# A change to a kernel

A Trainium2 kernel in Tile. Each change is traced through the code before it is run; then its result is given, and at the end why.

## The inputs

From the reference program:

~~~python
D_MODEL = 1024
BATCH = 1
SEQ = 256
DEPTH = 2
GRID_W = 64
CTX_LEN = 256
HEAD_DIM = 64
Q_BLOCK = 128
ROPE_THETA = 10000.0
EPS = 1e-6
N_EVEN = (DEPTH + 1) // 2
N_ODD = DEPTH // 2
A_WIDTH = D_MODEL // 2
A_GROUPS = A_WIDTH // HEAD_DIM
CHUNK = 128
B_HEADS = D_MODEL // (4 * HEAD_DIM)
B_WIDTH = B_HEADS * 2 * HEAD_DIM
E_SPLITS = (A_WIDTH, 2 * A_WIDTH, 2 * A_WIDTH + B_WIDTH, 2 * A_WIDTH + 2 * B_WIDTH)
E_IN = 2 * A_WIDTH + 3 * B_WIDTH
C_HEADS = (D_MODEL // 2) // HEAD_DIM
C_KV_HEADS = 2
C_GROUP = C_HEADS // C_KV_HEADS
C_WIDTH = C_HEADS * HEAD_DIM
C_KV_WIDTH = C_KV_HEADS * HEAD_DIM
D_WIDTH = D_MODEL // 2
D_BLOCKS = D_WIDTH // HEAD_DIM
CONV_W = 4
LRU_C = 8.0
O_SPLITS = (C_WIDTH, C_WIDTH + C_KV_WIDTH, C_WIDTH + 2 * C_KV_WIDTH, C_WIDTH + 2 * C_KV_WIDTH + D_WIDTH)
O_IN = C_WIDTH + 2 * C_KV_WIDTH + 2 * D_WIDTH
FFN_DIM = 2816
N_EXPERTS = 8
TOP_K = 2
kernel_name = 'hybrid_diffusion_gmlp_diffattn_gqa_rglru_moe'
~~~

The reference program's inputs, by name, type and shape:

~~~text
x: float32 [1, 256, 1024]
c: float32 [1, 1024]
ctx: float32 [1, 256, 1024]
c_ctx: float32 [1024]
w_mod: float32 [2, 1024, 6144]
b_mod: float32 [2, 6144]
norm_mix_g: float32 [2, 1024]
norm_ffn_g: float32 [2, 1024]
w_out: float32 [2, 1024, 1024]
e_w_in: float32 [1, 1024, 2560]
a_norm_g: float32 [1, 512]
a_ws: float32 [1, 8, 128, 128]
a_bs: float32 [1, 8, 128]
b_qnorm_g: float32 [1, 64]
b_knorm_g: float32 [1, 64]
b_lq1: float32 [1, 64]
b_lk1: float32 [1, 64]
b_lq2: float32 [1, 64]
b_lk2: float32 [1, 64]
b_subln_g: float32 [1, 128]
ffn_w1: float32 [1, 1024, 2816]
ffn_w3: float32 [1, 1024, 2816]
ffn_w2: float32 [1, 2816, 1024]
o_w_in: float32 [1, 1024, 1792]
c_qnorm_g: float32 [1, 64]
c_knorm_g: float32 [1, 64]
d_conv_w: float32 [1, 4, 512]
d_conv_b: float32 [1, 512]
d_wa: float32 [1, 2, 8, 64, 64]
d_ba: float32 [1, 2, 512]
d_wx: float32 [1, 2, 8, 64, 64]
d_bx: float32 [1, 2, 512]
d_lambda: float32 [1, 2, 512]
router_w: float32 [1, 1024, 8]
router_b: float32 [1, 8]
moe_w1: float32 [1, 8, 1024, 2816]
moe_w3: float32 [1, 8, 1024, 2816]
moe_w2: float32 [1, 8, 2816, 1024]
~~~

## The kernel

This version passes the check below. Parts that the changes do not touch are left out, as marked.

~~~python
# ... lines 1 to 4 stand in the diff
import concourse.bass as bass
import concourse.tile as tile
from concourse import mybir
from concourse.bass_utils import run_bass_kernel_spmd
F32 = mybir.dt.float32
F32R = mybir.dt.float32r
I32 = mybir.dt.int32
AF = mybir.ActivationFunctionType
# ... lines 13 to 16 left out
D = 1024
T = 256
FF = 2816
NE = 8
EPS = 1e-6
GRID_W = 64
# ... lines 23 to 37 stand in the diff
    cos = np.zeros((T, 64), np.float32)
    sin = np.zeros((T, 64), np.float32)
    for a, pos in enumerate((t // GRID_W, t % GRID_W)):
        ang = pos.astype(np.float32)[:, None] * freqs[None, :]
        for b, sgn in enumerate((1.0, -1.0)):
            o = a * 32 + b * 16
            cos[:, o:o + 16] = np.cos(ang)
            sin[:, o:o + 16] = sgn * np.sin(ang)
# ... lines 46 to 52 left out
    c[:, C_LOW:C_LOW + 64] = np.tril(np.ones((8, 8)), -1).reshape(1, 64)
    c[:, C_E:C_E + 8] = np.arange(8)
    c[:, C_CAP:C_CAP + 8] = np.array(CAPS) + 0.5
# ... lines 56 to 58 left out
def layout(inputs):
    a = {n: np.ascontiguousarray(np.asarray(v)) for n, v in inputs.items()}
    wr = a["router_w"][0].reshape(8, 128, NE).transpose(1, 0, 2).reshape(128, 64)
    vec = np.concatenate([a[n].reshape(-1, 128).T for n, _ in SMALL] + [wr], axis=1)
    brow = np.zeros((32, 512), np.float32)
    for q, (l, s) in enumerate(DEFERRED):
        for half in range(2):
            brow[q * 4 + half * 2:q * 4 + half * 2 + 2] = a["b_mod"][l, s * 1024 + half * 512:s * 1024 + half * 512 + 512]
    gone = [n for n, _ in SMALL if n != "norm_ffn_g"] + ["router_w"]
    return {**{n: v for n, v in a.items() if n not in gone}, "vec": np.ascontiguousarray(vec), "brow": brow, "cst": shape_constants()}
FILL = dict(
    k0=((0, 6),), v0=((0, 8),), va0=((0, 7),), ua0=((0, 9), (0, 4), (0, 5)), out0=(),
    ffn=((), ((0, 10),), ((0, 11),), ((1, 0), (1, 4)), ((1, 2), (1, 5)), ((1, 1), (1, 6)), ((1, 3), (1, 7)), ((1, 8), (1, 9)), ((1, 10), (1, 11))),
)
VEC = ((0, 9),)
DEFERRED = ((0, 2), (0, 5), (1, 2), (1, 3), (1, 4), (1, 5))
class Net:
    def __init__(self, tc, I, out):
        self.tc, self.nc, self.I, self.out = tc, tc.nc, I, out
# ... lines 78 to 83 stand in the diff
    def spawn(self, gen, delay=0):
        task = [delay, gen]
        self.tasks.append(task)
        if delay <= 0:
            self.advance(task)
# ... lines 89 to 93 left out
    def pump(self, n=1):
        for _ in range(n):
            for task in list(self.tasks):
                task[0] -= 1
                if task[0] <= 0:
                    self.advance(task)
    def drain(self):
        while self.tasks:
            self.pump()
    def pool(self, name, bufs=1, **k):
        return self.tc.tile_pool(name=name, bufs=bufs, reuse_waits="tile", **k)
    def ps(self, name="ps"):
        return self.pp.tile([128, 512], F32, tag="ps", name=name)
    def row(self, name="row", dt=F32):
        return self.rp.tile([128, 512], dt, tag="row", name=name)
    def split(self, hi, lo, src):
# ... lines 110 to 129 stand in the diff
            if w["raw"] is None:
                a, b = w["shape"]
                w["raw"] = self.wtile("raw", F32)[:, 0:a * b].rearrange("p (a b) -> p a b", a=a)
                for p0, p1, src in w["parts"]:
                    self.load = self.nc.sync.dma_start(w["raw"][p0:p1], src() if callable(src) else src)
            if w["split"] and splits > 0:
                splits -= 1
                if w["hl"] is None:
                    a, b = w["shape"]
                    hi, lo = (self.wtile(k, F32R)[:, 0:a * b].rearrange("p (a b) -> p a b", a=a) for k in ("whi", "wlo"))
                    nc, raw = self.nc, w["raw"]
                    nc.scalar.activation(hi, raw, AF.Copy)
                    n = 0 if self.share is None else int(self.share * b) // 32 * 32
                    nc.vector.tensor_tensor(lo[:, :, n:], raw[:, :, n:], hi[:, :, n:], op=ALU.subtract)
                    if n:
                        nc.gpsimd.tensor_tensor(lo[:, :, :n], raw[:, :, :n], hi[:, :, :n], op=ALU.subtract)
                    w["hl"] = (hi, lo)
    def W(self, key):
        w = self.plan[self.pos]
        assert w["key"] == key, (w["key"], key)
        self.ahead(None, 1 if w["split"] else 0)
        self.pos += 1
        self.last = w["raw"]
        return w["hl"] if w["split"] else w["raw"]
    def mm3(self, o, lh, ll, rh, rl, start, stop):
        mm = self.nc.tensor.matmul
        mm(o, lh, rh, start=start, stop=False)
        mm(o, lh, rl, start=False, stop=False)
        mm(o, ll, rh, start=False, stop=stop)
    def powm(self, out, ss, n):
        g = self.nc.gpsimd
        g.tensor_scalar(out, ss, 1.0 / n, EPS, op0=ALU.mult, op1=ALU.add)
        g.tensor_tensor(out, out, self.mhalf[:, 0:out.shape[-1]] if len(out.shape) == 2 else self.mhalf, op=ALU.pow)
    def setup(self):
        nc, I, es = self.nc, self.I, self.es
# ... lines 165 to 170 stand in the diff
        cp = self.cp
        vec = cp.tile([128, I["vec"].shape[1]], F32, name="vec")
        nc.sync.dma_start(vec, I["vec"])
        self.ahead(2, 0)
        cst = cp.tile([128, C_N], F32, name="cst")
        nc.sync.dma_start(cst[:, 0:C_ID + 128], I["cst"][:, 0:C_ID + 128])
        self.cst = cst
        self.ident = cst[:, C_ID:C_ID + 128]
        X = self.xp.tile([128, 4, D], F32, name="X")
        self.X = X
        for b in range(4):
            nc.sync.dma_start(X[:, b], I["ctx" if b > 1 else "x"][0, (b % 2) * 128:(b % 2 + 1) * 128])
# ... lines 183 to 188 left out
        self.rows = ExitStack()
        self.rp = self.rows.enter_context(self.pool("rows", bufs=11, side="right"))
# ... lines 191 to 246 left out
    def setup0(self, p):
        nc, I, cp, cst = self.nc, self.I, self.cp, self.cst
# ... lines 249 to 264 left out
        for i, nm in enumerate(("b_lq1", "b_lk1", "b_lq2", "b_lk2")):
# ... lines 266 to 275 left out
    def plan_mod(self, *chunks):
        for l, ci in chunks:
            for h in range(2):
                src = self.I["w_mod"][l, h * 512:(h + 1) * 512, ci * 512:(ci + 1) * 512]
                self.plan_w(("mod", l, ci, h), src.rearrange("(k p) f -> p k f", p=128), (4, 512), False)
    def mod_chunk(self, l, ci, delay=1):
        nc, I = self.nc, self.I
        s, half = ci // 2, ci % 2
        ps = self.ps("pmod")
        for h in range(2):
            raw = self.W(("mod", l, ci, h))
            for k in range(4):
                nc.tensor.matmul(ps[k * 32:k * 32 + 32], self.cv[:, h * 4 + k], raw[:, k], start=h == 0, stop=h == 1,
                                 tile_position=(0, 32 * k))
# ... lines 290 to 316 left out
        nc.vector.tensor_tensor(out, out, b.unsqueeze(2).broadcast_to([128, 4, 2]), op=ALU.add)
        return
        yield
    def mod_vec(self, p, l, ci, delay):
        v = self.nc.vector
        s, half = ci // 2, ci % 2
        acc = [p.tile([128, 512], F32, tag="macc", name="macc", bufs=4) for _ in range(1 if l == 1 and s > 1 else 2)]
        for h in range(2):
            raw = self.W(("mod", l, ci, h))
# ... lines 326 to 363 left out
    def mod_wide(self, pool, l, s, js=(0,), out=None, col=None):
# ... lines 365 to 369 left out
        for j in js:
            G = pool.tile([128, D], F32, tag="ga", name="ga", bufs=len(js)) if out is None else out
            src = d.rearrange("(a j) f -> j a f", j=2)[j]
            nc.sync.dma_start(G.rearrange("p (a f) -> p a f", a=2), src.partition_broadcast(128))
            Gs.append(G)
        if col is not None:
            src = d.rearrange("(a j) (k p) -> j p a k", j=2, p=128)[0]
# ... lines 377 to 379 left out
    def rms(self, b, scratch):
        nc = self.nc
        ss = self.mp.tile([128, 2], F32, tag="ss", name="ss", bufs=8)
        rs = self.mp.tile([128, 1], F32, tag="rs", name="rs", bufs=8)
# ... lines 384 to 388 left out
    def rstd(self, b, out):
        rs = self.rms(b, out)
        for i, o in enumerate(out):
            self.nc.vector.tensor_scalar(o, self.X[:, b, i * 512:(i + 1) * 512], rs, None, op0=ALU.mult)
    def norm_T(self, l, which, b, xn, k4):
# ... lines 394 to 400 left out
        pt = self.ps("ptn")
        t = self.row("nt")
        for i in range(4):
            cs = slice(i * 128, (i + 1) * 128)
# ... lines 405 to 414 left out
    def norm_block(self, l, which, b, ready=None):
# ... lines 416 to 422 left out
    def until(self, cond):
        while not cond():
            self.pump()
    def plan_rows(self, key, wsrc, n):
        nk = 2048 // n
        for h in range(8 // nk):
            self.plan_w((key, h), wsrc[h * nk * 128:(h + 1) * nk * 128].rearrange("(k p) f -> p k f", p=128), (nk, n))
    def rows_half(self, key, h, ps, blocks, n, w=None):
        nk = 2048 // n
# ... lines 432 to 442 left out
        ps = [self.ps() for _ in blocks]
# ... lines 444 to 460 left out
    def head_norm_rope(self, ps, nh, tabs, b, perm=False):
        nc = self.nc
        W = nh * 64
        t1, qn = self.row("t1")[:, 0:W], self.row("qn")[:, 0:W]
        ss = self.mp.tile([128, 8], F32, tag="hss", name="hss", bufs=4)[:, 0:nh]
        rs = self.mp.tile([128, 8], F32, tag="hrs", name="hrs", bufs=4)[:, 0:nh]
        v3 = lambda a: a.rearrange("p (h d) -> p h d", d=64)
        nc.scalar.activation(t1, ps, AF.Square)
        nc.vector.tensor_reduce(ss, v3(t1), axis=AX.X, op=ALU.add)
# ... lines 470 to 493 left out
        nc.scalar.activation(out, ps, AF.Copy, scale=0.5)
# ... lines 495 to 498 left out
    def split_evac(self, hi, lo, ps):
        self.nc.scalar.activation(hi, ps, AF.Copy)
        self.nc.vector.tensor_tensor(lo, ps, hi, op=ALU.subtract)
# ... lines 502 to 508 left out
        order = [h * 4 + k for h in halves for k in range(4)]
# ... lines 510 to 515 left out
        def mm(kk, b, ps, w):
            bs = slice(b * 128, (b + 1) * 128)
            self.mm3(ps, yT[0][:, kk, bs], yT[1][:, kk, bs], w[0][:, kk % 4], w[1][:, kk % 4], kk == order[0], kk == order[-1])
        y_tile(order[0])
        y_tile(order[1])
        ps = [self.ps() for _ in blocks]
        for i, kk in enumerate(order):
# ... lines 523 to 554 left out
        nk = (4 - kb0) * 128
        Ps, ss = [], []
# ... lines 557 to 570 left out
        pt = self.ps("pt")
        for kb in range(nk // 128):
            nc.tensor.transpose(pt[:, kb * 128:(kb + 1) * 128], Ps[0][:, kb * 128:(kb + 1) * 128], self.ident)
        PT = self.row("PT")
# ... lines 575 to 588 left out
        nc.vector.tensor_tensor(v3(yb), v3(po), r4.unsqueeze(2).broadcast_to([128, 4, 128]), op=ALU.mult)
        nc.gpsimd.tensor_tensor(v3(yb), v3(yb), self.sub.unsqueeze(1).broadcast_to([128, 4, 128]), op=ALU.mult)
    def startup(self, mp):
        nc = self.nc
        X4 = range(4)
        with self.pool("start") as p:
# ... lines 595 to 597 left out
            def turn(b, xn):
                for k4 in range(2):
                    pt = self.ps("ptn")
                    for i in range(4):
                        nc.tensor.transpose(pt[:, i * 128:(i + 1) * 128], xn[k4][:, i * 128:(i + 1) * 128], self.ident)
                    dst = xT[:, k4 * 4:k4 * 4 + 4, b * 128:(b + 1) * 128]
                    src = pt.rearrange("p (k t) -> p k t", k=4)
                    if k4:
                        nc.vector.tensor_copy(dst, src)
                    else:
                        nc.scalar.activation(dst, src, AF.Copy)
# ... lines 609 to 633 left out
            self.drain()
# ... lines 635 to 638 left out
            self.drain()
# ... lines 640 to 645 left out
    def layer0_mixer(self):
# ... lines 647 to 651 left out
        ps = self.startup(p)
        with self.pool("mix0b") as p:
# ... lines 654 to 685 left out
                    po = self.ps("po")
# ... lines 687 to 695 left out
                ss = self.mp.tile([128, 1], F32, tag="ss", name="ss", bufs=8)
                rs = self.mp.tile([128, 1], F32, tag="rs", name="rs", bufs=8)
# ... lines 698 to 729 left out
            self.drain()
# ... lines 731 to 745 left out
    def plan_ffn(self):
        I = self.I
        last = FF // 256 - 1
# ... lines 749 to 766 left out
                gh = p.tile([128, 2, 512], F32R, tag="gh", name="gh", bufs=2)
                gl = p.tile([128, 2, 512], F32R, tag="gl", name="gl", bufs=2)
                ws = [self.W(("ffn_w1", c)), None]
                parts = (slice(0, 256), slice(256, 512)) if c == 0 else (slice(0, 512),)
                po = {(f, m): self.ps("ph") for f in range(2) for m in range(2)} if c == 0 else {}
# ... lines 772 to 780 left out
                                po[f, m] = self.ps("ph")
# ... lines 782 to 794 left out
            def down(cs, gs):
                ws = [self.W(("ffn_w2", c)) for c in cs]
                steps = [(g, w, f) for g, w in zip(gs, ws) for f in range(2)]
                for b2 in range(2):
                    py = {(b, n): self.ps("py") for b in (0, 1) for n in (0, 1)}
                    for i, ((gh, gl), w, f) in enumerate(steps):
                        for b in range(2):
                            bs = slice((b2 * 2 + b) * 128, (b2 * 2 + b + 1) * 128)
                            for n in range(2):
                                ns = slice(n * 512, (n + 1) * 512)
                                self.mm3(py[b, n], gh[:, f, bs], gl[:, f, bs], w[0][:, f, ns], w[1][:, f, ns], i == 0, i == len(steps) - 1)
                            self.pump()
                        if b2 == 0 and i == 0:
                            self.ahead()
                    for (b, n), o in py.items():
                        ns = slice(n * 512, (n + 1) * 512)
                        y, x = Y[:, b2 * 2 + b, ns], self.X[:, b2 * 2 + b, ns]
                        if cs[0] == 0:
                            nc.vector.tensor_copy(y, o)
                        elif cs[-1] < last:
                            nc.vector.tensor_tensor(y, y, o, op=ALU.add)
                        else:
                            t = self.row("res")
                            nc.vector.tensor_tensor(t, o, G[b2][:, ns], op=ALU.mult)
                            nc.vector.tensor_tensor(x, x, t, op=ALU.add)
                            if n == 1:
                                self.spawn(self.norm_block(1, 0, b2 * 2 + b, self.ready))
# ... lines 822 to 837 left out
        for m, dst in enumerate((rs, ivs)):
# ... lines 839 to 894 left out
            pt = self.ps("pt")
# ... lines 896 to 914 left out
        for nm, c0 in (("q", 0), ("kv", 512), ("xr", 1280), ("g", 768)):
# ... lines 916 to 921 left out
    def layer1_mixer(self, p, yr):
# ... lines 923 to 928 left out
        ready = self.ready
        with ExitStack() as es:
# ... lines 931 to 940 left out
            R = lp.tile([128, 4, 2, 512], F32, name="R")
            rs = [R[:, :, d] for d in range(2)]
# ... lines 943 to 980 left out
            def attention():
                while not all((n, b) in ready for n in "qk" for b in range(2 if n == "q" else 4)):
                    yield 1
                for b in range(2):
                    po = self.ps("po")
# ... lines 986 to 996 left out
            def xr_proj():
                for c in range(2):
                    hi, lo = self.W(("xr", c))
                    for f in range(2):
                        t = c * 2 + f
                        cs = slice(f * 128, (f + 1) * 128)
# ... lines 1003 to 1016 left out
            def gate_proj():
                for c in range(2):
                    hi, lo = self.W(("g", c))
                    for f in range(2):
                        cs = slice(f * 128, (f + 1) * 128)
# ... lines 1022 to 1036 left out
            self.drain()
    def moe_consts(self, p):
        nc, v = self.nc, self.nc.vector
        AB = p.tile([128, 2, 8], F32, name="AB")
        self.BA = p.tile([128, 2, D], F32, tag="xt", name="BA", bufs=1)
        for i in range(2):
            self.mod_wide(None, 1, 3 + i, out=self.BA[:, i], col=AB[:, i])
        for half in range(2):
            gr = self.row("gr")
            cs = slice(half * 512, (half + 1) * 512)
# ... lines 1047 to 1058 left out
        self.pl = {}
        self.ss = p.tile([128, 2, 2], F32, name="ssr")
# ... lines 1061 to 1064 left out
    def ranks(self, t, out, x, n):
        v = self.nc.vector
        m = x.shape[1]
        gt = t.tile([128, m, n, n], F32, tag=f"gt{n}", name=f"gt{n}")
# ... lines 1069 to 1071 left out
        v.tensor_tensor(gt, a, b, op=ALU.is_gt)
        v.tensor_tensor(eq, a, b, op=ALU.is_equal)
        v.tensor_tensor(eq, eq, low.unsqueeze(1).broadcast_to([128, m, n, n]), op=ALU.mult)
        v.tensor_tensor(gt, gt, eq, op=ALU.add)
        v.tensor_reduce(out, gt, axis=AX.X, op=ALU.add)
    def moe_norm(self, b, c):
        nc, v = self.nc, self.nc.vector
        cs = slice(c * 512, (c + 1) * 512)
# ... lines 1080 to 1082 left out
        if c:
            rs = self.mp.tile([128, 1], F32, tag="rs", name="rs", bufs=8)
# ... lines 1085 to 1087 left out
        pt = self.ps("pth")
# ... lines 1089 to 1095 left out
            self.pl[b] = self.ps("pl")
# ... lines 1097 to 1100 left out
        pl = self.pl[b][:, 0:8]
        for k in range(4):
            nc.tensor.matmul(pl, xT[:, k * 128:(k + 1) * 128], self.wrA[:, c * 4 + k], start=c + k == 0, stop=c * 4 + k == 7)
        if c:
# ... lines 1105 to 1107 left out
            last = v.tensor_scalar(self.V[:, 4 + b], rank[:, 0], 1.5, None, op0=ALU.is_lt)
# ... lines 1109 to 1112 left out
    def route(self, p, t, first):
        nc, v = self.nc, self.nc.vector
        cst = self.cst
# ... lines 1116 to 1126 left out
        self.slot = p.tile([128, 2, 8], F32, name="slot")
# ... lines 1128 to 1136 left out
        R = t.tile([128, 7, 7], F32, name="R")
        v.tensor_tensor(R, rk.broadcast_to([128, 7, 7]), cst[:, C_E:C_E + 7].unsqueeze(2).broadcast_to([128, 7, 7]), op=ALU.is_equal)
        def order(n, dst, src):
            VR = self.row("VR")[:, 0:n * 49].rearrange("p (n a b) -> p n a b", n=n, a=7)
            v.tensor_tensor(VR, src[:, :, 1:8].unsqueeze(2).broadcast_to([128, n, 7, 7]), R.unsqueeze(1).broadcast_to([128, n, 7, 7]), op=ALU.mult)
            v.tensor_copy(dst[:, :, 0:1], src[:, :, 0:1])
            v.tensor_reduce(dst[:, :, 1:8], VR, axis=AX.X, op=ALU.add)
        order(6, S[:, 0:6], V)
        over = t.tile([128, 8], F32, name="over")
        v.tensor_tensor(over, S[:, 1], cst[:, C_CAP:C_CAP + 8], op=ALU.is_gt)
# ... lines 1147 to 1150 left out
        v.tensor_reduce(over[:, 0:1], over, axis=AX.X, op=ALU.max)
        v.tensor_copy(ints[:, 16:17], over[:, 0:1])
        self.ints = ints
        slots(slice(1, 8), S)
        mx = t.tile([128, 2], F32, name="mx")
        b8 = lambda a: a.unsqueeze(2).broadcast_to([128, 2, 8])
        v.tensor_reduce(mx, lg, axis=AX.X, op=ALU.max)
        v.tensor_tensor(lg, lg, b8(mx), op=ALU.subtract)
        nc.scalar.activation(lg, lg, AF.Exp)
        v.tensor_tensor(lg, lg, sel, op=ALU.mult)
        v.tensor_reduce(mx, lg, axis=AX.X, op=ALU.add)
        v.reciprocal(mx, mx)
# ... lines 1163 to 1399 stand in the diff
            for b in range(2):
                nc.scalar.activation(self.hh[:, b], self.X[:, 2 + b], AF.Copy)
# ... lines 1402 to 1430 stand in the diff
        for m in range(2):
            for b in range(2):
                cs = slice(m * 512, (m + 1) * 512)
                self.nc.sync.dma_start(self.out[0, b * 128:(b + 1) * 128, cs], self.X[:, b, cs])
    def build(self):
# ... lines 1436 to 1441 left out
        self.plan.append(q1)
        for nm, c0 in (("k0", 1536), ("v0", 2048), ("va0", 512), ("ua0", 0)):
            self.plan_rows(nm, w[:, c0:c0 + 512], 512)
            self.plan_mod(*FILL[nm])
        self.plan_out(0, (1, 0))
        self.plan_mod(*FILL["out0"])
# ... lines 1448 to 1454 stand in the diff
            ya, yb = self.layer0_mixer()
            self.layer0_out(ya, yb)
        self.ffn0()
        with self.pool("yr", bufs=4) as yp:
            yr = [yp.tile([128, 512], F32, tag="row", name="yr") for _ in range(4)]
            self.share = None
            with self.pool("mix1") as p:
                self.layer1_mixer(p, yr)
            with self.pool("moea") as p, self.pool("ga1") as gp, self.pool("moew") as wx:
                self.pa = p
                self.rows.close()
# ... lines 1466 to 1472 stand in the diff
                    def y_tile(t):
                        if t < 4:
                            pt = self.ps()[:, 0:256]
                            for b in range(2):
                                nc.tensor.transpose(pt[:, b * 128:(b + 1) * 128], yr[b][:, t * 128:(t + 1) * 128], self.ident)
                            self.split_evac(yT[0][:, t], yT[1][:, t], pt)
                        else:
                            self.split(yT[0][:, t], yT[1][:, t], yr[t // 2][:, (t % 2) * 256:(t % 2 + 1) * 256])
                    self.out_proj(1, y_tile, yT, range(2), (1, 0), G, lambda b, c: self.spawn(self.moe_norm(b, c)))
                    self.drain()
                self.rows.close()
# ... lines 1484 to 1488 left out
def kernel(**inputs):
    arrs = layout(inputs)
    nc = bacc.Bacc("TRN2", target_bir_lowering=False, num_devices=1)
    I = {n: nc.dram_tensor(f"in_{n}_dram", a.shape, mybir.dt.from_np(a.dtype), kind="ExternalInput").ap() for n, a in arrs.items()}
    out = nc.dram_tensor("out_0_dram", (1, T, D), F32, kind="ExternalOutput").ap()
# ... lines 1494 to 1497 left out
~~~

## The check

Each version is built for the chip and then run in the instruction-level simulator with its race detector on. The run must end, and the outputs must be finite and agree with the reference within bounds. A version can fail by a data race, a semaphore race, a deadlock, NaN or inf, wrong values, a read of memory that it has not written, or a refusal by the build. The simulator fills memory that was never written with NaN and refuses most reads of bytes that still belong to an earlier tile. Tile gives a tile its slot at its first write; tiles of one tag take their slots in the order in which the code first writes them, while other ready work may be reordered; a deadlock over slots is found when the kernel is built. The race detector takes semaphore waits and drains, with what follows from them, as order. Queue order serves between TensorE's matmuls and transposes, except in the row-tile case below; on another engine it does not order a compute instruction's write after an earlier compute instruction's read, whatever the distance. It also counts as data races, when nothing orders them, two engines on one PSUM bank and 32-partition quadrant, reads included; two matmuls from different row tiles of one tiling mode into one bank and quadrant; and two Pool instructions in which different Q7 cores both read or both write the same 16 partitions, the cores being counted from each operand's start partition. A wait on an engine's compute instruction covers its earlier compute instructions. Most reads of SBUF or PSUM bytes last written under another tensor's name are refused, padding included.

## Change 1, to the kernel above

~~~diff
--- before.py
+++ after.py
@@ -1,4 +1,5 @@
 import math
+from collections import deque
 from contextlib import ExitStack, nullcontext
 import numpy as np
 import concourse.bacc as bacc
@@ -23,15 +24,24 @@
 LAM_INIT = 0.8 - 0.6 * math.exp(0.0)
 C_ID, C_TRI, C_IOTA, C_IOTA2, C_COS, C_SIN, C_Z, C_Z1, C_LOW, C_E, C_CAP = 0, 128, 256, 384, 512, 640, 768, 832, 896, 960, 968
 C_N = 976
-CAPS = (128, 192, 128, 128, 128, 64, 64, 64)
+GROUPS = (1, 5, 3, 3, 3, 2, 2, 2)
+CAPS = tuple(32 * g for g in GROUPS)
+BUNDLES = (
+    (((0, 0),) * 4,),
+    (tuple((1, g) for g in range(4)), ((1, 4), (2, 0), (2, 1), (2, 2))),
+    (((5, 0), (5, 1), (6, 0), (6, 1)),),
+    (((3, 0), (3, 1), (3, 2), (4, 0)), ((4, 1), (4, 2), (7, 0), (7, 1))),
+)
+LEFT = (7, 3, 5, 3, 1, 2, 1, 1)
+EXTRA = 6
+CHUNKS = ((0, 1024), (1024, 1024), (2048, 768))
 LRU_GROUPS = ((0, 1), (2, 3))
-STEPS = (0,) * 6 + (5, 5, 1, 5, 5, 1, 5, 5, 1, 6, 6, 1, 6, 6, 1, 7, 7, 1, 6) + (2,) * 6 + (6,) + (3,) * 6 + (7,) + (4,) * 6 + (7,) * 3
 def shape_constants():
     c = np.zeros((128, C_N), np.float32)
     c[:, C_ID:C_ID + 128] = np.eye(128)
     c[:, C_TRI:C_TRI + 128] = np.triu(np.ones((128, 128)), 1)
     c[:, C_IOTA:C_IOTA + 128] = np.arange(128)
-    c[:, C_IOTA2:C_IOTA2 + 128] = np.arange(128) % 64
+    c[:, C_IOTA2:C_IOTA2 + 128] = np.arange(128) % 32
     half = 16
     freqs = np.float32(10000.0) ** (-np.arange(half, dtype=np.float32) / np.float32(half))
     t = np.arange(T)
@@ -78,6 +88,7 @@
         self.es = ExitStack()
         self.cnt = {}
         self.xw = None
+        self.ring = deque()
         self.share = self.after = None
         self.tasks = []
         self.plan, self.pos = [], 0
@@ -110,20 +121,28 @@
         a = self.nc.scalar.activation(hi, src, AF.Copy)
         return a.ins, self.nc.vector.tensor_tensor(lo, src, hi, op=ALU.subtract).ins
     def extra_weights(self, pool, raw, split, last=None):
-        self.xw = (pool, raw, split) if pool is not None else None
+        if pool is None:
+            self.ring = deque(x for x in self.ring if x[0] is self.wp)
+            self.xw = None
+        else:
+            self.ring.extendleft([(pool, "raw", raw)] * raw)
+            self.xw = (pool, raw, split)
         self.xend = 1 << 30 if last is None else 1 + max(i for i, w in enumerate(self.plan) if w["key"] == last)
     def wtile(self, kind, dt):
-        base = 3 if kind == "raw" else 2
-        more = 0 if self.xw is None else self.xw[1 if kind == "raw" else 2]
+        if kind == "raw":
+            pool, tag, bufs = self.ring[0]
+            self.ring.rotate(-1)
+            return pool.tile([128, 2048], dt, tag=tag, name="raw", bufs=bufs)
+        more = 0 if self.xw is None else self.xw[2]
         i = self.cnt[kind] = self.cnt.get(kind, -1) + 1
-        own = i % (base + more) < base
-        return (self.wp if own else self.xw[0]).tile([128, 2048], dt, tag=kind, name=kind, bufs=base if own else more)
+        own = i % (2 + more) < 2
+        return (self.wp if own else self.xw[0]).tile([128, 2048], dt, tag=kind, name=kind, bufs=2 if own else more)
     def plan_w(self, key, src, shape, split=True):
         parts = src if isinstance(src, list) else [(0, 128, src)]
         self.plan.append(dict(key=key, parts=parts, shape=shape, split=split, raw=None, hl=None))
     def ahead(self, raws=None, splits=None):
         more = self.xw or (None, 0, 0)
-        raws = 3 + more[1] if raws is None else raws
+        raws = len(self.ring) if raws is None else raws
         splits = 1 + more[2] if splits is None else splits
         end = self.pos + raws if self.xw is None else min(self.pos + raws, self.xend)
         for w in self.plan[self.pos:end]:
@@ -165,6 +184,7 @@
         self.cp = es.enter_context(self.pool("const"))
         self.xp = es.enter_context(self.pool("xres"))
         self.wp = es.enter_context(self.pool("weights"))
+        self.ring.extend([(self.wp, "raw", 3)] * 3)
         self.mp = es.enter_context(self.pool("small", bufs=2))
         self.dp = es.enter_context(self.pool("dram", space=bass.MemoryType.DRAM))
         self.pp = es.enter_context(self.pool("psum", bufs=8, space=PSUM))
@@ -1163,237 +1183,235 @@
         v.tensor_tensor(gate, lg, b8(mx), op=ALU.mult)
         order(2, S[:, 6:8], gate)
         self.gate_s = S[:, 6:8]
-    def spare(self, kind):
-        i = self.cnt[kind] = self.cnt.get(kind, -1) + 1
-        o = i % 3 * 512 if kind == "x" else 1536 + i % 2 * 256
-        return self.X[:, 2:4].rearrange("p b d -> p (b d)")[:, o:o + (512 if kind == "x" else 256)]
-    def dispatch(self, p, r, base, light, out):
+    def dispatch(self, p, quad, X, out):
         nc, v = self.nc, self.nc.vector
-        n = 64 if light else 128
+        alone = quad[0] == quad[1]
         P = p.tile([128, 2, 128], F32R, tag="P1h", name="P1h", bufs=2)
-        iota = self.cst[:, (C_IOTA2 if light else C_IOTA):][:, 0:128]
+        runs = []
+        for s, (r, g) in enumerate(quad):
+            if runs and runs[-1][0] == r:
+                runs[-1][3] += 32
+            else:
+                runs.append([r, 32 * g, 32 * s, 32])
         with self.tc.issue_after(self.after) if self.after is not None else nullcontext():
-            for b in range(2):
-                v.tensor_scalar(P[:, b], iota, float(base), self.slot[:, b, r:r + 1], op0=ALU.add, op1=ALU.is_equal)
+            for r, base, c, n in runs:
+                iota = self.cst[:, (C_IOTA2 if alone else C_IOTA):][:, 0:n]
+                for b in range(2):
+                    v.tensor_scalar(P[:, b, c:c + n], iota, float(base), self.slot[:, b, r:r + 1], op0=ALU.add, op1=ALU.is_equal)
         yield 1
         rows = []
         for m in range(2):
             pg = self.ps("pg")
             for i, (src, b) in enumerate(((self.hh, 0), (self.hl, 0), (self.hh, 1), (self.hl, 1))):
-                nc.tensor.matmul(pg[0:n], P[:, b, 0:n], src[:, b, m * 512:(m + 1) * 512], start=i == 0, stop=i == 3)
+                nc.tensor.matmul(pg, P[:, b], src[:, b, m * 512:(m + 1) * 512], start=i == 0, stop=i == 3)
             g = self.row("g")
-            nc.scalar.activation(g[0:n], pg[0:n], AF.Copy)
+            if m:
+                v.tensor_copy(g, pg)
+            else:
+                nc.scalar.activation(g, pg, AF.Copy)
             rows.append(g)
         yield 1
-        if light:
-            X = self.spare("x").rearrange("p (k t) -> p k t", k=8)
-        else:
-            X = self.pa.tile([128, 2, 8, 128], F32R, tag="xt", name="xt", bufs=1)
-        nk = 512 // n
-        for k0 in range(0, 8, nk):
+        for m in range(2):
             pg = self.ps("pgt")
-            for k in range(nk):
-                kk = k0 + k
-                nc.tensor.transpose(pg[:, k * n:(k + 1) * n], rows[kk // 4][0:n, (kk % 4) * 128:(kk % 4 + 1) * 128], self.ident[0:n, 0:n])
-            flat = lambda a: a.rearrange("p k t -> p (k t)")
-            if light:
-                nc.scalar.activation(flat(X), pg, AF.Copy)
+            for k in range(4):
+                nc.tensor.transpose(pg[:, k * 128:(k + 1) * 128], rows[m][:, k * 128:(k + 1) * 128], self.ident)
+            dst = X[:, m * 4:m * 4 + 4].rearrange("p k t -> p (k t)")
+            if m:
+                v.tensor_copy(dst, pg)
             else:
-                self.split_evac(flat(X[:, 0, k0:k0 + nk]), flat(X[:, 1, k0:k0 + nk]), pg)
+                nc.scalar.activation(dst, pg, AF.Copy)
         yield 1
         pt = self.ps("ptd")
         for b in range(2):
             nc.tensor.transpose(pt[:, b * 128:(b + 1) * 128], P[:, b].bitcast(F32), self.ident)
         for b in range(2):
-            nc.tensor.matmul(pt[:, 256:257], P[:, b].bitcast(F32), self.gate_s[:, b, r:r + 1], start=b == 0, stop=b == 1)
-        PT = p.tile([128, 2, 128], F32R, tag="PT1h", name="PT1h", bufs=4)
+            nc.tensor.matmul(pt[:, 256:264], P[:, b].bitcast(F32), self.gate_s[:, b], start=b == 0, stop=b == 1)
+        PT = p.tile([128, 2, 128], F32, tag="PT1h", name="PT1h", bufs=4)
         gs = p.tile([128, 1], F32, tag="gs", name="gs", bufs=4)
         v.tensor_copy(PT, pt[:, 0:256].rearrange("p (b t) -> p b t", b=2))
-        after = v.tensor_copy(gs, pt[:, 256:257])
-        if r == 0:
+        if len(runs) == 1:
+            after = v.tensor_copy(gs, pt[:, 256 + runs[0][0]:257 + runs[0][0]])
+        else:
+            for s, (r, _) in enumerate(quad):
+                ss = slice(s * 32, s * 32 + 32)
+                after = v.tensor_copy(gs[ss], pt[ss, 256 + r:257 + r])
+        if self.after is None:
             self.after = after.ins
-        out["light" if light else "full"] = (X, PT, gs)
+        out.append((X, PT, gs))
     def moe_src(self, nm, r, rows, cols):
         def src():
             w = self.I[nm][0, 0:1] if r == 0 else self.I[nm][0, bass.ds(self.eidx[r], 1)]
             return w[:, rows, cols].rearrange("o (k p) f -> p (o k) f", p=128)
         return src
     @staticmethod
-    def moe_jobs(order):
-        return {r: (r, 0 if CAPS[r] >= 128 else None, CAPS[r] - 64 if CAPS[r] % 128 else None) for r in order}
-    @staticmethod
-    def moe_steps(jobs, order):
-        seen, steps = {}, []
-        for r in order:
-            c0 = seen.get(r, 0)
-            seen[r] = c0 + 512
-            steps.append((*jobs[r], c0, min(512, FF - c0)))
-        return steps
-    def plan_moe(self, steps):
-        for t in range(len(steps) + 1):
-            if t < len(steps):
-                r, full, light, c0, n = steps[t]
-                nk = 2048 // n
-                for h in range(8 // nk):
-                    for nm in ("moe_w1", "moe_w3"):
-                        self.plan_w((nm, r, c0, h), self.moe_src(nm, r, slice(h * nk * 128, (h + 1) * nk * 128), slice(c0, c0 + n)),
-                                    (nk, n), full is not None)
-            if t > 0:
-                r, full, light, c0, n = steps[t - 1]
-                for j in range(n // 256):
-                    self.plan_w(("moe_w2", r, c0, j), self.moe_src("moe_w2", r, slice(c0 + j * 256, c0 + (j + 1) * 256), slice(0, D)),
-                                (2, 1024), full is not None)
-    def experts(self, p, steps, started=None):
+    def moe_phases(bundles):
+        n = len(bundles) * len(CHUNKS)
+        yield "up", 0, 0
+        yield "up", 0, 1
+        for t in range(1, n):
+            yield "up", t, 0
+            yield "down", t - 1, 0
+            yield "up", t, 1
+        yield "down", n - 1, 0
+    def plan_moe(self, tag, bundles):
+        for kind, t, m in self.moe_phases(bundles):
+            bundle = bundles[t // len(CHUNKS)]
+            c0, n = CHUNKS[t % len(CHUNKS)]
+            rs = sorted({r for quad in bundle for r, _ in quad})
+            for i in range(4 if kind == "up" else n // 256):
+                for r in rs:
+                    if kind == "up":
+                        src = self.moe_src(("moe_w1", "moe_w3")[m], r, slice(i * 256, (i + 1) * 256), slice(c0, c0 + n))
+                        self.plan_w((tag, kind, t, m, i, r), src, (2, n), False)
+                    else:
+                        src = self.moe_src("moe_w2", r, slice(c0 + i * 256, c0 + (i + 1) * 256), slice(0, D))
+                        self.plan_w((tag, kind, t, m, i, r), src, (2, D), False)
+    def experts(self, p, tag, bundles, started=None):
         nc, v = self.nc, self.nc.vector
         mm = nc.tensor.matmul
-        halves = (slice(0, 64), slice(64, 128))
-        wide = (slice(0, 512), slice(512, 1024))
-        D_ = {step[0]: {} for step in steps}
-        D_.update(started or {})
-        def start(t):
-            r, full, light, c0, _ = steps[t]
-            if c0 > 0 or r in (started or {}):
+        nch = len(CHUNKS)
+        ready = {0: started} if started is not None else {}
+        acc, st = {}, {}
+        def start(b):
+            if b in ready or b >= len(bundles):
                 return
-            if full is not None:
-                self.spawn(self.dispatch(p, r, full, False, D_[r]))
-            if light is not None:
-                self.spawn(self.dispatch(p, r, light, True, D_[r]))
-        def first(r, c0, n):
-            d = D_[r]
-            full, light = d.get("full"), d.get("light")
-            nk = 2048 // n
-            ph = [self.ps("ph") for _ in range(2)] if full else None
-            pl = self.ps("pl") if light else None
-            for h in range(8 // nk):
-                raws = []
-                for m, nm in enumerate(("moe_w1", "moe_w3")):
-                    w = self.W((nm, r, c0, h))
-                    raws.append(self.last)
-                    if full:
-                        for k in range(nk):
-                            kk = h * nk + k
-                            self.mm3(ph[m][:, 0:n], full[0][:, 0, kk], full[0][:, 1, kk], w[0][:, k], w[1][:, k], kk == 0, kk == 7)
-                            if k % 2 == 1:
-                                self.pump()
-                            if k == 1:
-                                self.ahead()
+            ready[b] = []
+            n = len(bundles[b])
+            X = self.pa.tile([128, n, 8, 128], F32, tag="xt" if n > 1 else "xq", name="xt", bufs=1)
+            for q, quad in enumerate(bundles[b]):
+                self.spawn(self.dispatch(p, quad, X[:, q], ready[b]))
+        def products(quad, outs, lhs, w, n, first, last):
+            if quad[0] == quad[1]:
+                for s in range(n // 256):
+                    ss = slice(s * 32, s * 32 + 32)
+                    mm(outs[0][ss, 0:256], lhs[:, ss], w[quad[0][0]][:, s * 256:(s + 1) * 256], start=first, stop=last, tile_position=(0, s * 32))
+                return
+            for h in range(len(outs)):
+                cs = slice(h * 512, min(n, h * 512 + 512))
+                if quad[0][0] == quad[3][0]:
+                    mm(outs[h][:, 0:cs.stop - cs.start], lhs, w[quad[0][0]][:, cs], start=first, stop=last)
+                    continue
+                for s, (r, _) in enumerate(quad):
+                    ss = slice(s * 32, s * 32 + 32)
+                    mm(outs[h][ss, 0:cs.stop - cs.start], lhs[:, ss], w[r][:, cs], start=first, stop=last, tile_position=(0, s * 32))
+        def parts(quad, n):
+            return [256] if quad[0] == quad[1] else [min(512, n - c) for c in range(0, n, 512)]
+        def places(quad, n):
+            return n // 8 if quad[0] == quad[1] else 128
+        def experts_of(bundle):
+            return sorted({r for quad in bundle for r, _ in quad})
+        def up(t, m):
+            b, (c0, n) = t // nch, CHUNKS[t % nch]
+            bundle = bundles[b]
+            ph = [[self.ps("ph") for _ in parts(quad, n)] for quad in bundle]
+            for i in range(4):
+                w = {r: self.W((tag, "up", t, m, i, r)) for r in experts_of(bundle)}
+                for k in range(2):
+                    kk = i * 2 + k
+                    for q, quad in enumerate(bundle):
+                        products(quad, ph[q], ready[b][q][0][:, kk], {r: x[:, k] for r, x in w.items()}, n, kk == 0, kk == 7)
+                        self.pump()
+                self.ahead()
+            if m == 0:
+                st[t] = [[p.tile([128, 512], F32, tag="silu", name="silu", bufs=4) for _ in x] for x in ph]
+            for q, quad in enumerate(bundle):
+                for h, wd in enumerate(parts(quad, n)):
+                    ps = slice(0, places(quad, n))
+                    s, o = st[t][q][h][ps, 0:wd], ph[q][h][ps, 0:wd]
+                    if m == 0:
+                        nc.scalar.activation(s, o, AF.Silu)
                     else:
-                        self.ahead()
-                if light:
-                    for k in range(nk):
-                        kk = h * nk + k
-                        for m in range(2):
-                            mm(pl[halves[m], 0:n], light[0][:, kk], raws[m][:, k], start=kk == 0, stop=kk == 7)
+                        v.tensor_tensor(s, s, o, op=ALU.mult)
+        def turn(t):
+            b, (c0, n) = t // nch, CHUNKS[t % nch]
+            hid = []
+            for q, quad in enumerate(bundles[b]):
+                g = p.tile([128, 8, 128], F32, tag="gt", name="gt", bufs=2)
+                m = places(quad, n)
+                for h, wd in enumerate(parts(quad, n)):
+                    pt = self.ps("ptg")
+                    nf = wd // 128
+                    for f in range(nf):
+                        nc.tensor.transpose(pt[:, f * m:(f + 1) * m], st[t][q][h][0:m, f * 128:(f + 1) * 128], self.ident[0:m, 0:m])
+                    dst = g[:, h * 4:h * 4 + nf, 0:m]
+                    src = pt[:, 0:nf * m].rearrange("p (f t) -> p f t", f=nf)
+                    if h:
+                        v.tensor_copy(dst, src)
+                    else:
+                        nc.scalar.activation(dst, src, AF.Copy)
+                    yield 1
+                hid.append(g)
+            st[t] = hid
+        def down(t):
+            b, (c0, n) = t // nch, CHUNKS[t % nch]
+            bundle = bundles[b]
+            py = [[self.ps("py") for _ in parts(quad, D)] for quad in bundle]
+            for i in range(n // 256):
+                w = {r: self.W((tag, "down", t, 0, i, r)) for r in experts_of(bundle)}
+                for f in range(2):
+                    ff = i * 2 + f
+                    for q, quad in enumerate(bundle):
+                        g = st[t][q]
+                        if quad[0] == quad[1]:
+                            s = ff // 2
+                            lhs = g[:, ff % 2, s * 32:s * 32 + 32]
+                            for s in range(4):
+                                ss = slice(s * 32, s * 32 + 32)
+                                mm(py[q][0][ss, 0:256], lhs, w[quad[0][0]][:, f, s * 256:(s + 1) * 256], start=ff == 0, stop=ff == n // 128 - 1, tile_position=(0, s * 32))
+                        else:
+                            products(quad, py[q], g[:, ff], {r: x[:, f] for r, x in w.items()}, D, ff == 0, ff == n // 128 - 1)
                         self.pump()
-            st = {}
-            if full:
-                s = self.row("silu")
-                nc.scalar.activation(s[:, 0:n], ph[0][:, 0:n], AF.Silu)
-                v.tensor_tensor(s[:, 0:n], s[:, 0:n], ph[1][:, 0:n], op=ALU.mult)
-                st["full"] = s
-            if light:
-                s = self.row("silu")
-                lo64, up64 = halves
-                nc.scalar.activation(s[up64, 0:n], pl[lo64, 0:n], AF.Silu)
-                v.tensor_tensor(s[up64, 0:n], s[up64, 0:n], pl[up64, 0:n], op=ALU.mult)
-                st["light"] = s
-            return st
-        def turn(st, n):
-            if "full" in st:
-                s = st["full"]
-                pt = self.ps("ptg")
-                for f in range(n // 128):
-                    nc.tensor.transpose(pt[:, f * 128:(f + 1) * 128], s[:, f * 128:(f + 1) * 128], self.ident)
-                gh = p.tile([128, 512], F32R, tag="gth", name="gth", bufs=2)
-                gl = p.tile([128, 512], F32R, tag="gtl", name="gtl", bufs=2)
-                self.split_evac(gh[:, 0:n], gl[:, 0:n], pt[:, 0:n])
-                st["g"] = (gh, gl)
-            if "light" in st:
-                s = st["light"]
-                up64 = halves[1]
-                pt = self.ps("ptg")
-                for f in range(n // 128):
-                    nc.tensor.transpose(pt[:, f * 64:(f + 1) * 64], s[up64, f * 128:(f + 1) * 128], self.ident[up64, up64])
-                gf = self.spare("g")
-                v.tensor_copy(gf[:, 0:n // 2], pt[:, 0:n // 2])
-                st["gf"] = gf
-            st["turned"] = True
-            return
-            yield
-        def second(r, c0, n, st):
-            d = D_[r]
+                self.ahead()
             if c0 == 0:
-                d["py"] = [self.ps("py") for _ in range(2)] if "full" in d else None
-                d["pz"] = self.ps("pz") if "light" in d else None
-            assert st.get("turned")
-            for j in range(n // 256):
-                w = self.W(("moe_w2", r, c0, j))
-                raw = self.last
-                for f in range(2):
-                    ff = j * 2 + f
-                    a, z = c0 == 0 and ff == 0, c0 + n == FF and ff == n // 128 - 1
-                    if "full" in d:
-                        gh, gl = (g[:, ff * 128:(ff + 1) * 128] for g in st["g"])
-                        for m in range(2):
-                            self.mm3(d["py"][m], gh, gl, w[0][:, f, wide[m]], w[1][:, f, wide[m]], a, z)
-                        self.pump()
-                    if "light" in d:
-                        for m in range(2):
-                            mm(d["pz"][halves[m]], st["gf"][:, ff * 64:(ff + 1) * 64], raw[:, f, wide[m]], start=a, stop=z)
-                        self.pump()
-                    if f == 0:
-                        self.ahead()
-        def scaled(y, gs, parts):
-            t = self.row("y")
-            for ps, cs in parts:
-                v.scalar_tensor_tensor(t[ps], y[ps], gs[ps], self.G2[ps, cs], op0=ALU.mult, op1=ALU.mult)
-            return t
-        def scatter(m, PT, y):
-            for b in range(2):
-                po = self.ps("po")
-                mm(po, PT[:, b].bitcast(F32), y, start=True, stop=True)
-                acc = self.X[:, b, wide[m]]
-                v.tensor_tensor(acc, acc, po, op=ALU.add)
-        def finish(r):
-            d = D_[r]
-            if "full" in d:
-                _, PT, gs = d["full"]
-                ys = [scaled(d["py"][m], gs, [(slice(0, 128), wide[m])]) for m in range(2)]
+                acc[b] = [p.tile([128, 2, 512], F32, tag="yacc", name="yacc", bufs=3) for _ in bundle]
+            for q, quad in enumerate(bundle):
+                for h, wd in enumerate(parts(quad, D)):
+                    y, o = acc[b][q][:, h, 0:wd], py[q][h][:, 0:wd]
+                    if c0 == 0:
+                        nc.scalar.activation(y, o, AF.Copy)
+                    else:
+                        v.tensor_tensor(y, y, o, op=ALU.add)
+        def finish(b):
+            for q, quad in enumerate(bundles[b]):
+                _, PT, gs = ready[b][q]
+                y = acc[b][q]
+                if quad[0] == quad[1]:
+                    z = p.tile([128, 2, 512], F32, tag="yacc", name="yacc", bufs=3)
+                    nc.gpsimd.memset(z, 0.0)
+                    for s in range(4):
+                        ss, cs = slice(s * 32, s * 32 + 32), slice(s * 256, s * 256 + 256)
+                        v.scalar_tensor_tensor(z[ss, s // 2, s % 2 * 256:s % 2 * 256 + 256], y[ss, 0, 0:256], gs[ss], self.G2[ss, cs], op0=ALU.mult, op1=ALU.mult)
+                    y = z
+                else:
+                    for m in range(2):
+                        v.scalar_tensor_tensor(y[:, m], y[:, m], gs, self.G2[:, m * 512:(m + 1) * 512], op0=ALU.mult, op1=ALU.mult)
                 yield 2
                 for m in range(2):
-                    scatter(m, PT, ys[m])
-                    yield 1
-            if "light" in d:
-                _, PT, gs = d["light"]
-                y = scaled(d["pz"], gs, zip(halves, wide))
-                yield 2
-                for m in range(2):
-                    scatter(m, PT[halves[m]], y[halves[m]])
-                    yield 1
+                    for b2 in range(2):
+                        po = self.ps("po")
+                        mm(po, PT[:, b2], y[:, m], start=True, stop=True)
+                        x = self.X[:, b2, m * 512:(m + 1) * 512]
+                        v.tensor_tensor(x, x, po, op=ALU.add)
+                        yield 1
         start(0)
-        self.until(lambda: D_[steps[0][0]])
-        prev = None
-        for t in range(len(steps) + 1):
-            if t < len(steps):
-                r, _, _, c0, n = steps[t]
-                if t + 1 < len(steps):
-                    start(t + 1)
-                st = first(r, c0, n)
-                self.share = None
-                cur = (r, c0, n, st)
-                self.spawn(turn(st, n), 2)
+        for kind, t, m in self.moe_phases(bundles):
+            b, c = divmod(t, nch)
+            if kind == "up":
+                if c == 0 and m == 0:
+                    self.until(lambda: len(ready[b]) == len(bundles[b]))
+                if c == 1 and m == 0:
+                    start(b + 1)
+                up(t, m)
+                if m == 1:
+                    self.spawn(turn(t), 1)
             else:
-                cur = None
-                self.drain()
-            if prev:
-                second(*prev)
-                if prev[1] + prev[2] == FF:
-                    self.spawn(finish(prev[0]))
-            prev = cur
+                self.until(lambda: not isinstance(st[t][0], list))
+                down(t)
+                if c == nch - 1:
+                    self.spawn(finish(b))
         self.drain()
     def moe(self, gp):
         nc = self.nc
-        steps = self.moe_steps(self.moe_jobs(STEPS), STEPS)
         with self.pool("moeb") as p:
             self.hh = p.tile([128, 2, D], F32R, name="hh")
             self.hl = p.tile([128, 2, D], F32R, name="hl")
@@ -1402,29 +1420,30 @@
                 for h in range(2):
                     hs = slice(h * 512, (h + 1) * 512)
                     last = (nc.vector if b else nc.gpsimd).tensor_tensor(self.hl[:, b, hs], self.X[:, 2 + b, hs], self.hh[:, b, hs].bitcast(F32), op=ALU.subtract)
-            zero = {}
+            zero = []
             def gate2():
                 yield 16
                 self.G2, = self.mod_wide(gp, 1, 5)
+            def first():
+                X = self.pa.tile([128, 8, 128], F32, tag="xq", name="xt", bufs=1)
+                self.spawn(self.dispatch(p, BUNDLES[0][0], X, zero))
             with self.pool("route") as t:
-                self.route(self.pa, t, lambda: self.spawn(self.dispatch(p, *steps[0][0:2], False, zero)))
+                self.route(self.pa, t, first)
             self.spawn(gate2())
+            self.ring.extendleft([(self.wp, kind, 2) for kind in ("whi", "wlo") for _ in range(2)])
             with self.tc.issue_after(last.ins):
                 self.ahead()
-            self.experts(p, steps, {0: zero})
+            self.experts(p, 0, BUNDLES, zero)
             self.store()
-            self.after = None
             any_over = nc.values_load(self.ints[0:1, 16:17], min_val=0, max_val=1)
             with self.tc.If(any_over > 0):
                 for r in range(NE):
-                    if r == 4:
-                        continue
                     over = nc.values_load(self.ints[0:1, 8 + r:9 + r], min_val=0, max_val=1)
                     with self.tc.If(over > 0):
+                        bundles = (tuple(tuple((r, g + j) for j in range(4)) for g in range(GROUPS[r], GROUPS[r] + LEFT[r], 4)),)
                         self.after = None
-                        steps = self.moe_steps({r: (r, CAPS[r], None)}, (r,) * 6)
-                        self.plan_moe(steps)
-                        self.experts(p, steps)
+                        self.plan_moe(1 + r, bundles)
+                        self.experts(p, 1 + r, bundles)
                 self.store()
             self.extra_weights(None, 0, 0)
     def store(self):
@@ -1448,7 +1467,7 @@
         self.plan_ffn()
         self.plan_in1()
         self.plan_out(1, (1, 0))
-        self.plan_moe(self.moe_steps(self.moe_jobs(STEPS), STEPS))
+        self.plan_moe(0, BUNDLES)
         self.setup()
         self.ready0, self.ready = set(), set()
         with ExitStack() as self.es2:
@@ -1466,7 +1485,7 @@
                 self.rp = self.rows.enter_context(self.pool("rows1", bufs=7, side="right"))
                 with self.pool("yT1", side="right") as yp1:
                     yT = [yp1.tile([128, 8, 256], F32R, name="y1" + s) for s in "hl"]
-                    self.extra_weights(wx, 7, 1)
+                    self.extra_weights(wx, EXTRA, 0)
                     self.share = 0.5
                     G = self.mod_wide(gp, 1, 2)
                     self.moe_consts(p)
~~~

### Trace

1. The diff, hunk by hunk.
- Constants: `GROUPS`, `CAPS`, `BUNDLES`, `LEFT`, `EXTRA`, `CHUNKS` replace `STEPS`; the `C_IOTA2` table becomes mod 32.
- `self.ring` picks the pool and tag of each raw weight tile; `ahead` looks `len(self.ring)` ahead.
- `dispatch` builds 128 columns as four 32-token groups; tags `P1h`, `PT1h`, `gs`, and `X` under `xt`/`xq`.
- `plan_moe` and `experts` become phases up/turn/down/finish; new tags `silu`, `gt`, `yacc`; F32 matmuls, some in column tiles.
- `moe`: `whi`/`wlo` slots join the ring; the overflow path uses `LEFT`. `build`: `extra_weights(wx, EXTRA, 0)`.

2. Space per partition. New: `silu` 4 × 2 KiB = 8, `gt` 2 × 4 = 8, `yacc` 3 × 4 = 12, `xq` 4: 32 KiB. Gone: `gth`/`gtl` 2 × 2 × 2 = 8, one `wx` raw of 8, one `whi` and one `wlo` of 8 each: 32 KiB. `xt` stays 8192 bytes (`[2,8,128]` F32, as `BA`). Net growth is zero, and in the earlier `rows1`/`yT1` phase it is negative (4 − 24).

3. Ring. It starts as three `(wp,"raw",3)`; `extendleft` adds six of `wx`, later two `whi` and two `wlo`: 13. Could a load wait on a tile whose readers are traced later? In bundle 3, `W` runs for experts 3, 4, 7 before any matmul. The third call reaches two tiles beyond a full cycle, on the slots of the first two. Those DMAs wait for matmuls that need only the three tiles loaded earlier, so nothing circles. The `whi`/`wlo` tiles keep 2048 four-byte elements and `bufs=2`; every later plan entry has `split=False`, so no split tile competes. Earlier `extra_weights` calls lie in omitted lines; nothing printed makes them collide.

4. Does a prefetch call `self.eidx` before `route`? Bundle 0 uses only expert 0: 3 × 8 up loads plus 4 + 4 + 3 down loads, 35 in all. A look-ahead of 9 or 13 stays inside them, and `r == 0` takes the static slice. Closed.

5. Plan against use: both walk `moe_phases`, with four `i` for up, `n // 256` for down, experts sorted. Shapes are 2·1024, 2·768 and 2·1024 elements, at most 2048. The keys match the assertion in `W`.

6. `dispatch` for the quad of four `(0, 0)`: one run, base 0, n = 128, iota mod 32, so slot j appears in columns j, 32+j, 64+j, 96+j. For `(1,4),(2,0),(2,1),(2,2)`: run 1 has base 128, c = 0, n = 32; run 2 has base 0, c = 32, n = 96. All 128 columns of P are written. `gate_s[:, b]` is [128, 8]; its `start` on columns 256:264 clears flags of a bank whose transposes are already complete and never accumulate; the Trainium skill's PSUM page says data are untouched. `gs` gets either a whole column or four 32-partition copies at legal starts. PT and all eight k blocks of X are written.

7. Up with `alone`. For n = 1024, slots 0..3 write `outs[0][ss, 0:256]` at column tile 32s; for n = 768, slots 0..2. Do the `start` flags destroy a neighbour's sum? The same page gives the zero region as bank × written quadrants, and each slot owns one quadrant. All use row tile 0, so no row-tile conflict exists. `places` gives 128 or 96, exactly the written partitions, and Silu, multiply and transposes stop there. Transposes of 96 rows fill `pt[:, 0:192]`, which is all that is copied.

8. Down with `alone`: ff = 0..7 or 0..5, `s = ff // 2` picks the hidden slot, `ff % 2` its 128-column half; the stored column is c0 + ff·128, matching `w[:, f]`. The inner `s` loop reuses the name after `lhs` is formed. All four quadrants of `py` are written. In `finish`, z is zero except 256 columns per quadrant; four copies in PT then sum to the right 1024 columns. The `memset` on Pool precedes DVE through tile dependencies. The inputs `y[ss]`, `gs[ss]`, `G2[ss]` share a quadrant.

9. Wide quads: n = 768 gives parts 512 and 256; turn writes g blocks 0..3 and 4..5, and down reads ff 0..5. Mixed quads index `w[r]` and one 32-row quadrant each. All outputs fit one bank.

10. Slot cycles. PSUM: two quads hold 4 `ph` banks, freed at the end of `up`; then 4 `py`. Two dispatches can want four `pg`, each released by a copy into `g`. `gt`: turn t+1 is spawned after down t, so two slots suffice. `silu`: the four of t+1 are written after 16 pumps, and turn t takes four steps.

11. `yacc`, 3 slots: acc0, z, acc1a, then acc1b takes the slot of acc0, whose last reader is the scaling into z. Bundle 2 adds one beside acc1's two; bundle 3 adds two beside acc2. `PT1h`: bundle 3's two take slots of bundle 0 and of bundle 1's first quad, whose readers do not need the new tiles. `xq` for bundle 2 and `xt` for bundle 3 wait only for finished up phases. No cycle.

12. `ready[b]` is filled in quad order because both dispatches yield alike. `until` in down tests `st[t][0]` for a list; `turn` replaces it with tiles. `gate2` sets G2 after 16 pumps; before the first `finish`, bundle 0's up phases for t = 0, 1, 2 and the downs supply far more.

13. Overflow. Slot 0 is expert 0 and may hold 256 tokens: groups 1..8 reach 288. Slots 1 and 2 reach 288 and 352, slot 3 224 against at most 170, slot 4 and later 224 or 192. `CAPS` feeds the comparison through `C_CAP`. `self.after = None` at each branch keeps an edge from crossing blocks. The filling of `ints[8:16]` is left out, but slot 4 now simply loads one more such value.

14. Forecast: the riskiest new access is the four column-tile groups of expert 0 sharing one bank; separate quadrants and a single row tile close it. Next is raw loads in `whi`/`wlo`, closed by the plan having no more splits. No printed line leads to a failure, so the version should pass; unseen ring users are the residual risk.

Verdict before the run: it passes the check (chance of passing: 77 in 100).

### Result

The version passed the check. It also gave the right result on a Trainium2 chip.

## Why change 1 passed

A near version read memory that it had not written, or went out of bounds:

~~~text
RuntimeError: Attempt to read data for psum tensor ph_6908 (id: 391) accessed memory that's potentially conflicting with
  - pgt_6750 (line 117, 
~~~

From that version to this one (the hunks that bear on the fault; one other is left out):

~~~diff
--- before.py
+++ after.py
@@ -1297,4 +1297,6 @@
         def parts(quad, n):
             return [256] if quad[0] == quad[1] else [min(512, n - c) for c in range(0, n, 512)]
+        def places(quad, n):
+            return n // 8 if quad[0] == quad[1] else 128
         def experts_of(bundle):
             return sorted({r for quad in bundle for r, _ in quad})
@@ -1315,5 +1317,6 @@
             for q, quad in enumerate(bundle):
                 for h, wd in enumerate(parts(quad, n)):
-                    s, o = st[t][q][h][:, 0:wd], ph[q][h][:, 0:wd]
+                    ps = slice(0, places(quad, n))
+                    s, o = st[t][q][h][ps, 0:wd], ph[q][h][ps, 0:wd]
                     if m == 0:
                         nc.scalar.activation(s, o, AF.Silu)
@@ -1325,13 +1328,16 @@
             for q, quad in enumerate(bundles[b]):
                 g = p.tile([128, 8, 128], F32, tag="gt", name="gt", bufs=2)
+                m = places(quad, n)
                 for h, wd in enumerate(parts(quad, n)):
                     pt = self.ps("ptg")
-                    for f in range(wd // 128):
-                        nc.tensor.transpose(pt[:, f * 128:(f + 1) * 128], st[t][q][h][:, f * 128:(f + 1) * 128], self.ident)
-                    dst = g[:, h * 4:h * 4 + wd // 128].rearrange("p f t -> p (f t)")
+                    nf = wd // 128
+                    for f in range(nf):
+                        nc.tensor.transpose(pt[:, f * m:(f + 1) * m], st[t][q][h][0:m, f * 128:(f + 1) * 128], self.ident[0:m, 0:m])
+                    dst = g[:, h * 4:h * 4 + nf, 0:m]
+                    src = pt[:, 0:nf * m].rearrange("p (f t) -> p f t", f=nf)
                     if h:
-                        v.tensor_copy(dst, pt[:, 0:wd])
+                        v.tensor_copy(dst, src)
                     else:
-                        nc.scalar.activation(dst, pt[:, 0:wd], AF.Copy)
+                        nc.scalar.activation(dst, src, AF.Copy)
                     yield 1
                 hid.append(g)
~~~

The easiest place to break is expert 0's third chunk, n = 768. `products` loops `for s in range(n // 256)`, so only slots 0, 1 and 2 run, and `ss` covers partitions 0 to 95 of the `ph` bank. Partitions 96 to 127 get no write under that name. `places` returns `n // 8`, which is 96 there and 128 for n = 1024. `st[t][q][h][ps, 0:wd], ph[q][h][ps, 0:wd]` confines Silu and the multiply to those rows. The `silu` tile is then also unwritten above row 95, so `turn` transposes `[0:m, ...]` with `self.ident[0:m, 0:m]` and copies only 2 × 96 = 192 columns.

The near version read `ph[q][h][:, 0:wd]`, all 128 partitions. Its message has a read of `ph_6908` meeting bytes of `pgt_6750`, a transpose output from `dispatch` in the same bank. `places` differs from 128 only for expert 0 at n = 768, so the printed hunks narrow the `ph` read there alone, by its last quadrant. The message names the tensors but not the partitions or the chunk. The deciding rule comes from the check: most reads of bytes last written under another tensor's name are refused, and the read of `ph_6908` was one. `down` uses only slots 0 to 2 for this chunk, as `s = ff // 2` with ff up to 5, so the dropped rows carry no result. What the near version would give on a chip is not run.

The trace in hindsight. Step 7 decided it: it counts slots 0 to 2 for n = 768 and matches `places`, 96, to the written partitions, the transposes and the 192 copied columns. Step 14 puts the bank sharing of four column tiles first, whereas the near run failed on the fourth, unwritten quadrant; step 7 had closed that too. Step 13's limit of 170 rests on a ranking by load in left-out lines, and step 4's static slice assumes expert 0 stays in slot 0, which `r == 0` prints. The pass settles the slot cycles of steps 3, 10 and 11 for the build, and that the space of step 2 suffices. Whether the run took the overflow branch of step 13 is not shown.

To carry over. Where column tiles fill one PSUM bank and a shorter last chunk drops a tile, compare the partitions written with those that every evacuation and transpose reads.
